# A change to a kernel

A Trainium2 kernel in raw Bass. Each change is traced through the code before it is run; then its result is given, and at the end why.

## The inputs

From the reference program:

~~~python
D_MODEL = 1024
BATCH = 1
SEQ = 256
DEPTH = 1
CHUNK = 64
ATTN_HEADS = 8
ATTN_KV_HEADS = 2
HEAD_DIM = 64
ATTN_WIDTH = ATTN_HEADS * HEAD_DIM
KV_WIDTH = ATTN_KV_HEADS * HEAD_DIM
ATTN_SCALE = HEAD_DIM ** -0.5
IDX_HEADS = 4
IDX_DIM = 64
IDX_ROPE_DIM = 32
IDX_SCALE = (IDX_HEADS ** -0.5) * (IDX_DIM ** -0.5)
IDX_TOPK_MAX = 256
QUERY_BLOCK = 128
POOL_GROUPS = 4
POOL_WINDOWS = (2, 4, 8, 16)
POOL_WIDTH = 512
POOL_GROUP_DIM = POOL_WIDTH // POOL_GROUPS
N_EXPERTS = 32
TOP_K = 4
EXPERT_DIM = D_MODEL
SWIGLU_ALPHA = 1.702
SWIGLU_LIMIT = 7.0
EXPERT_BLOCK = 256
ROPE_THETA = 10000.0
NORM_EPS = 1e-6
IN_SPLITS = (ATTN_WIDTH, KV_WIDTH, KV_WIDTH, IDX_HEADS * IDX_DIM, IDX_DIM, IDX_HEADS, POOL_WIDTH, D_MODEL, D_MODEL)
IN_WIDTH = ATTN_WIDTH + 2 * KV_WIDTH + IDX_HEADS * IDX_DIM + IDX_DIM + IDX_HEADS + POOL_WIDTH + 2 * D_MODEL
kernel_name = "hybrid_dsa_pool_moe_block"
_drawn_inputs = setup_inputs
def setup_inputs(seed: int = 0) -> dict:
    key = jax.random.key(seed)
    ks = jax.random.split(key, 24)
    L = DEPTH
    def normal(k, shape, scale):
        return jax.random.normal(k, shape, jnp.float32) * scale
    x = normal(ks[0], (BATCH, SEQ, D_MODEL), 1.0)
    offsets = jax.random.randint(ks[1], (BATCH, 1), 0, 16, dtype=jnp.int32) * CHUNK
    positions = jnp.arange(SEQ, dtype=jnp.int32)[None, :] + offsets
    return {
        "x": x,
        "positions": positions,
        "norm1_g": 1.0 + normal(ks[2], (L, D_MODEL), 0.05),
        "w_in": normal(ks[3], (L, D_MODEL, IN_WIDTH), D_MODEL ** -0.5),
        "q_norm_g": 1.0 + normal(ks[4], (L, HEAD_DIM), 0.05),
        "k_norm_g": 1.0 + normal(ks[5], (L, HEAD_DIM), 0.05),
        "idx_k_norm_g": 1.0 + normal(ks[6], (L, IDX_DIM), 0.05),
        "idx_k_norm_b": normal(ks[7], (L, IDX_DIM), 0.05),
        "w_branch_attn": normal(ks[8], (L, ATTN_WIDTH, D_MODEL), ATTN_WIDTH ** -0.5),
        "pool_mix_w": normal(ks[9], (L, POOL_GROUPS, POOL_GROUP_DIM, POOL_GROUP_DIM), POOL_GROUP_DIM ** -0.5),
        "pool_scale": 1.0 + normal(ks[10], (L, POOL_WIDTH), 0.05),
        "w_branch_pool": normal(ks[11], (L, POOL_WIDTH, D_MODEL), POOL_WIDTH ** -0.5),
        "w_out": normal(ks[12], (L, D_MODEL, D_MODEL), D_MODEL ** -0.5),
        "norm2_g": 1.0 + normal(ks[13], (L, D_MODEL), 0.05),
        "router_w": normal(ks[14], (L, D_MODEL, N_EXPERTS), D_MODEL ** -0.5),
        "router_b": normal(ks[15], (L, N_EXPERTS), 0.01),
        "w_gate_up": normal(ks[16], (L, N_EXPERTS, D_MODEL, 2 * EXPERT_DIM), D_MODEL ** -0.5),
        "b_gate_up": normal(ks[17], (L, N_EXPERTS, 2 * EXPERT_DIM), 0.02),
        "w_down": normal(ks[18], (L, N_EXPERTS, EXPERT_DIM, D_MODEL), EXPERT_DIM ** -0.5),
        "b_down": normal(ks[19], (L, N_EXPERTS, D_MODEL), 0.02),
    }
def setup_inputs(seed=0):
    import zlib
    import numpy as np
    out = dict(_drawn_inputs(seed))
    spreads = {}
    factors = {'q_norm_g': 2.762, 'b_gate_up': 5.549, 'b_down': 6.459}
    for name, (base, spread) in spreads.items():
        noise = np.random.default_rng([zlib.crc32(name.encode()), seed]).standard_normal(out[name].shape)
        drawn = base * np.exp(spread * noise) if base else spread * noise
        out[name] = __import__('jax').numpy.asarray(drawn.astype(out[name].dtype))
    for name, factor in factors.items():
        out[name] = (out[name] * factor).astype(out[name].dtype)
    return out
~~~

## The kernel

This version passes the check below. Parts that the changes do not touch are left out, as marked.

~~~python
import concourse.bass as bass
from concourse import mybir
from contextlib import ExitStack
P = 128
SEQ = 256
D = 1024
NB = SEQ // P
KC = D // P
HEADS, KV, HD = 8, 2, 64
IH, ID, IROPE = 4, 64, 32
CHUNK = 64
N_SEL = 64
GROUPS, PW = 4, 512
WINDOWS = (2, 4, 8, 16)
E, TOPK = 32, 4
T = 64
PAIRS = E // 2
BANK = 512
# ... lines 19 to 24 left out
K_IDENT, K_TRI, K_ONES, K_IOTA, K_INVF = 0, 128, 256, 384, 448
# ... lines 26 to 28 left out
P_G1, P_PS, P_G2 = 0, 8, 12
P_W = 20
GU_SLOTS, DN_SLOTS = 8, 2
SLOTS = GU_SLOTS + DN_SLOTS
HALVES = 12
PRE_UNITS = 24
UW = 4096
HW = 2048
# ... lines 37 to 48 left out
def block_kernel(nc, x_d, pos_d, w_in, w_a, w_b, w_out, mix_d, router_d, w_gu, w_dn, b_dn,
# ... lines 50 to 55 left out
    with ctx:
        def sb(name, width, dt=f32, parts=P):
            return ctx.enter_context(nc.sbuf_tensor(name, [parts, width], dt))
        def sem(name):
            return ctx.enter_context(nc.semaphore(name))
        def v3(ap, a):
            return ap.rearrange("p (a n) -> p a n", a=a)
# ... lines 63 to 67 left out
        half = [slot[s // 2][:, HW * (s % 2):HW * (s % 2) + HW] for s in range(HALVES)]
# ... lines 69 to 81 left out
        xgT_t, selb = scr[:, 4096:5120], scr[:, 5120:5376]
# ... lines 83 to 86 left out
        cols = sb("cols", P_W)
        bgu_t = sb("bgu", E * KC * 2)
        small = sb("small", 256)
        x_t = sb("x", NB * D)
        xn_t = sb("xn", NB * D)
        posi = sb("posi", NB, i32)
        n_t = sb("n_iter", 1, i32)
        rank_t = sb("rank", NB * E)
        g2_t = sb("g2", KC)
        gat_t = sb("gates", NB * E)
        ident = consts[:, K_IDENT:K_IDENT + P]
        tri = consts[:, K_TRI:K_TRI + P]
        ones = consts[:, K_ONES:K_ONES + P]
        iota = consts[:, K_IOTA:K_IOTA + T]
        invf = consts[:, K_INVF:K_INVF + 32]
        x = v3(x_t[:, :], NB)
        xn = v3(xn_t[:, :], NB)
        hT = v3(hT_t[:, :], KC)
# ... lines 105 to 127 left out
        sel = selb.rearrange("p (b e s) -> p b e s", b=NB, e=2)
        selg = [t.rearrange("p (e d s) -> p e d s", e=2, d=2) for t in selgb]
        rank, gat = v3(rank_t[:, :], NB), v3(gat_t[:, :], NB)
        bgu = bgu_t[:, :].rearrange("p (e c g) -> p e c g", e=E, c=KC)
        bd_sb, gatesT = dsb[0:E, :], selgT[0:E, 0:SEQ]
        rw = v3(selgT[:, 0:KC * E], KC)
        bank = [ctx.enter_context(nc.psum_tensor(f"bank{j}", [P, BANK], f32)) for j in range(8)]
        PAIR_BANKS = [(0, 1), (2, 3), (4, 5)]
        TB = [bank[6], bank[7]]
        GB, DB, TU, XY, SB = bank[0:2], bank[2], [bank[3], bank[6]], bank[4:6], bank[7]
        unit_in = [sem(f"unit_in{s}") for s in range(HALVES)]
        unit_used = [sem(f"unit_used{s}") for s in range(HALVES)]
        gu_in = [sem(f"gu_in{s}") for s in range(GU_SLOTS)]
# ... lines 141 to 147 stand in the diff
        dve_step = sem("dve_step")
        xn_ready = sem("xn_ready")
        t_ready = sem("t_ready")
        t_read = [sem("t_read0"), sem("t_read1")]
        job_ready, job_read = sem("job_ready"), sem("job_read")
        ms_ready, root_ready = sem("ms_ready"), sem("root_ready")
        trig_arg, trig_ready = sem("trig_arg"), sem("trig_ready")
        roped = sem("roped")
        relu_ready, relu_used = sem("relu_ready"), sem("relu_used")
        mixedT_ready = sem("mixedT_ready")
        att_masked, att_exp, prob_ready = sem("att_masked"), sem("att_exp"), sem("prob_ready")
        merged_ready, x2_ready = sem("merged_ready"), sem("x2_ready")
        lg_ready, ex_ready, gates_ready = sem("lg_ready"), sem("ex_ready"), sem("gates_ready")
        n_ready = sem("n_ready")
# ... lines 162 to 167 stand in the diff
        clipped = sem("clipped")
        sig_ready, act_ready = sem("sig_ready"), sem("act_ready")
        up_ready, prod_ready = sem("up_ready"), sem("prod_ready")
        d_done, d_copied = dn_used[1], sem("d_copied")
        JOBS = ["T0", "T1", "S", "X0", "X1", "Y0", "Y1", "Y2", "Y3"]
        done = {j: sem(f"{j}_done") for j in JOBS}
        read = {j: sem(f"{j}_read") for j in JOBS}
        groups = [(C_K, 512), (C_KI, 68), (C_Q, 512), (C_POOL, 512),
                  (C_GA, 512), (C_GA + 512, 512), (C_GP, 512), (C_GP + 512, 512)]
        def pre_unit_src(u):
            if u < 16:
                c0, n = groups[u // 2]
# ... lines 180 to 182 left out
            r = (u - r0) * 2 * P
            return w[r:r + 2 * P, :].rearrange("(k p) n -> p k n", p=P), 2 * D
        def gu_src(e, i):
            return w_gu[bass.ds(e * D + i * 2 * P, 2 * P), :].rearrange("(p k) n -> p (k n)", k=2)
        def dn_src(e, j):
# ... lines 188 to 207 stand in the diff
            def load_gu(i, e):
                sp.dma_start(gu_slot[i][:, :], gu_src(e, i % 4)).then_inc(gu_in[i], 16)
            def load_dn(j, e):
# ... lines 211 to 217 stand in the diff
                pre_unit(u)
            for j in range(DN_SLOTS):
                sp.sem_inc(dn_in[j], 16)
            for s in range(2):
                halves_used(s)
                load_gu(s, 0)
            sp.wait_ge(t_ready, TJ_O + 2)
# ... lines 225 to 228 left out
            sp.wait_ge(job_ready, 2 * (BJ_WA + NB))
# ... lines 230 to 232 left out
            sp.wait_ge(job_ready, 2 * (BJ_WB + NB))
# ... lines 234 to 239 left out
            with sp.Fori(0, n - 1) as it:
                this = sp.snap(2 * (it % PAIRS))
                after = sp.snap(2 * ((it + 1) % PAIRS))
                q = sp.snap(it + 1)
                q2 = sp.snap(2 * it + 2)
                q3 = sp.snap(2 * it + 3)
# ... lines 246 to 254 left out
                for j in range(DN_SLOTS):
                    sp.wait_ge(dn_used[j], q3)
                    load_dn(j, after)
            last = sp.snap(2 * n)
            for j in range(DN_SLOTS):
                sp.wait_ge(dn_used[j], last)
                load_dn(j, E - 1)
            credit = sp.snap(n + 1)
            for j in range(4):
                b, h = j // 2, j % 2
                sp.wait_ge(read[f"Y{j}"], credit)
                sp.dma_start(out_d[b * P:(b + 1) * P, 512 * h:512 * h + 512], x[:, b, 512 * h:512 * h + 512]).then_inc(out_done, 16)
            sp.wait_ge(out_done, 64)
        @block.gpsimd
        def _(pool_e):
            pool_e.wait_ge(unit_in[0], 16)
            pool_e.dma_start(consts[:, P:K_W], consts_d[:, P:K_W]).then_inc(small_in, 16)
            pool_e.dma_start(rows[:, :], rows_d.to_broadcast([P, R_W])).then_inc(small_in, 16)
            pool_e.dma_start(posi[:, :], pos_d).then_inc(small_in, 16)
            pool_e.wait_ge(unit_in[2], 16)
# ... lines 275 to 280 stand in the diff
            pool_e.dma_start(rw, router_d.rearrange("(k p) e -> p k e", p=P)).then_inc(rw_in, 16)
        @block.scalar
        def _(act):
            def root(col, n, which):
                act.wait_ge(ms_ready, which)
                nc.scalar.activation(small[:, col:col + n], small[:, col:col + n], ACT.Sqrt).then_inc(root_ready, 1)
            act.dma_start(ident, consts_d[:, 0:P]).then_inc(ident_in, 16)
            act.dma_start(cols[:, :], cols_d).then_inc(cols_in, 16)
            for s in (*gu_copied, act_ready, d_copied, d_copied, read["T0"], read["T1"], read["S"]):
                act.sem_inc(s, 1)
            for b in range(NB):
                act.wait_ge(x_in[b], 16)
                nc.scalar.activation(xn[:, b, :], x[:, b, :], ACT.Square, accum_out=small[:, 128 + b:129 + b]).then_inc(xn_ready, 1)
# ... lines 294 to 347 left out
            for j in range(2):
                tcopy(TJ_MIX + j, mixedT[:, 2 * j:2 * j + 2, :])
            for b in range(NB):
                tcopy(TJ_O + b, attnT[:, :, b * P:b * P + P])
# ... lines 352 to 358 stand in the diff
                act.wait_ge(xn_ready, NB + 2 * b + 1)
                nc.scalar.activation(xn[:, b, :], x[:, b, :], ACT.Copy, scale=small[:, 128 + b:129 + b]).then_inc(xn_ready, 1)
            for b in range(NB):
                act.wait_ge(lg_ready, b + 1)
                nc.scalar.activation(rr[:, 128 + 32 * b:160 + 32 * b], rr[:, 40 * b:40 * b + E], ACT.Exp,
                                     bias=small[:, 190 + b:191 + b]).then_inc(ex_ready, 1)
            act.wait_ge(gatesT_ready, NB)
            nc.scalar.activation(gatesT, SB[0:E, 0:SEQ], ACT.Copy).then_inc(gatesT_read, 1)
# ... lines 367 to 370 left out
            def sigmoid(count):
                act.wait_ge(clipped, count)
                nc.scalar.activation(sg, gu1[:, :, 0, :], ACT.Sigmoid, scale=ALPHA).then_inc(sig_ready, 1)
            def copy_d(e, count):
                act.wait_ge(d_done, count)
                nc.scalar.activation(dsb[:, 512 * e:512 * e + 512], DB[:, :], ACT.Copy).then_inc(d_copied, 1)
            def pair(q, q1, q2, q3, last):
                act.wait_ge(done["S"], q)
                nc.scalar.activation(selgT, SB[:, :], ACT.Copy).then_inc(read["S"], 1)
                copy_gu(1, q, q2)
                sigmoid(q2)
                copy_d(0, q2)
                if not last:
                    copy_gu(0, q1, q3)
                    sigmoid(q3)
                copy_d(1, q3)
# ... lines 387 to 395 left out
        def _(dve):
            steps = [0]
            def step(ins):
                steps[0] += 1
                ins.then_inc(dve_step, 1)
                dve.wait_ge(dve_step, steps[0])
# ... lines 402 to 407 left out
            def gained(j, c0, b, gain):
                dve.wait_ge(t_ready, j + 1)
                g = cols[:, gain + c0:gain + c0 + 4].unsqueeze(2).to_broadcast([P, 4, P])
                V.tensor_tensor(hT[:, c0:c0 + 4, b * P:b * P + P], v3(TB[j % 2][:, :], 4), g, ALU.mult).then_inc(t_read[j % 2], 1)
            dve.wait_ge(cols_in, 16)
            for j in range(4):
                gained(TJ_X + j, 4 * (j % 2), j // 2, P_G1)
            dve.wait_ge(xn_ready, NB)
# ... lines 416 to 422 left out
            step(V.tensor_scalar(angs[4], angs[2], MAGIC, None, ALU.add))
            step(V.tensor_scalar(angs[2], angs[4], MAGIC, None, ALU.subtract))
            for part in two_pi_parts():
                step(V.scalar_tensor_tensor(out=angs[0], in0=angs[2], scalar=-part, in1=angs[0], op0=ALU.mult, op1=ALU.add))
# ... lines 427 to 437 stand in the diff
                cb = cos[:, :, ::stride].unsqueeze(2).to_broadcast([P, NB, nh, half])
                sb_ = sin[:, :, ::stride].unsqueeze(2).to_broadcast([P, NB, nh, half])
                x1, x2 = src[:, :, :, 0:half], src[:, :, :, half:2 * half]
                t = [r[:, 0:NB * nh * half].rearrange("p (b h n) -> p b h n", b=NB, h=nh) for r in rtmp]
# ... lines 442 to 445 left out
                for o in outs:
                    V.tensor_tensor(o[:, :, :, 0:half], t[0], t[1], ALU.subtract)
                    ins = V.tensor_tensor(o[:, :, :, half:2 * half], t[2], t[3], ALU.add)
# ... lines 449 to 461 left out
            q4 = qq.rearrange("p b (h n) -> p b h n", h=HEADS)
# ... lines 463 to 494 left out
            for b in range(NB):
                nk = P * (b + 1)
                short_read(dve, (TJ_L0, TJ_L1)[b] + 2)
                step(V.tensor_scalar(score[:, b, 0:nk], relu[:, 0, 0:nk], wi3[:, b, 0:1], None, ALU.mult))
                for h in range(1, IH):
                    ins = V.scalar_tensor_tensor(out=score[:, b, 0:nk], in0=relu[:, h, 0:nk], scalar=wi3[:, b, h:h + 1],
# ... lines 501 to 513 left out
            for b in range(NB):
                nk = P * (b + 1)
# ... lines 516 to 529 left out
            for b in range(NB):
                nk = P * (b + 1)
# ... lines 532 to 547 left out
            def gated(j0, b, gate):
                j = j0 + b
                for h in range(2):
                    dve.wait_ge(job_ready, 2 * j + 1 + h)
                    V.tensor_tensor(gate[:, b, 512 * h:512 * h + 512], bank[PAIR_BANKS[j % 3][h]][:, :],
                                    gate[:, b, 512 * h:512 * h + 512], ALU.mult).then_inc(job_read, 1)
            for b in range(NB):
                gated(BJ_WA, b, siga)
            for b in range(NB):
                gated(BJ_WB, b, sigp)
                dve.wait_ge(job_read, 2 * (BJ_WB + b) + 2)
                V.tensor_tensor(siga[:, b, :], siga[:, b, :], sigp[:, b, :], ALU.add).then_inc(merged_ready, 1)
# ... lines 560 to 562 left out
            rex = v3(rr[:, 128:192], NB)
            rwork = v3(rr[:, 512:592], NB)
            msk = v3(rr[:, 640:704], NB)
            gex = v3(rr[:, 704:768], NB)
            notm = v3(rr[:, 768:832], NB)
# ... lines 568 to 583 stand in the diff
                j = TJ_R[b]
                dve.wait_ge(t_ready, j + 1)
                V.scalar_tensor_tensor(out=lgp[:, b, 0:E], in0=TB[j % 2][:, 0:E], scalar=small[:, 128 + b:129 + b],
                                       in1=rows[:, R_RB:R_RB + E], op0=ALU.mult, op1=ALU.add).then_inc(t_read[j % 2], 1)
                dve.wait_ge(t_read[j % 2], j // 2 + 1)
                step(V.max(out=tops[:, 8 * b:8 * b + 8], in_=lgp[:, b, 0:E]))
                step(V.memset(tops[:, 8 * b + TOPK:8 * b + 8], PAD))
                step(V.match_replace(out=rwork[:, b, :], in_to_replace=tops[:, 8 * b:8 * b + 8], in_values=lgp[:, b, :], imm_value=REPL))
# ... lines 592 to 619 stand in the diff
            for r in (2, 3):
                step(V.scalar_tensor_tensor(out=small[:, 223:224], in0=cnt, scalar=float(r * T), in1=small[:, 223:224], op0=ALU.is_gt, op1=ALU.add))
            V.tensor_scalar(n_t[:, :], small[:, 223:224], float(PAIRS), float(PAIRS), ALU.mult, ALU.add).then_inc(n_ready, 1)
            dve.wait_ge(n_ready, 1)
            def make_gates():
                dve.wait_ge(ex_ready, 2)
                step(V.tensor_tensor(gex, rex, msk, ALU.mult))
                step(V.tensor_reduce(out=small[:, 220:222], in_=gex, op=ALU.add, axis=AX))
                step(V.reciprocal(small[:, 220:222], small[:, 220:222]))
                V.tensor_tensor(gat, gex, small[:, 220:222].unsqueeze(2).to_broadcast([P, NB, E]), ALU.mult).then_inc(gates_ready, 1)
                dve.wait_ge(gates_ready, 1)
            def take_xgT(count):
                for h in range(2):
# ... lines 633 to 640 stand in the diff
                    g = gat[:, b, bass.ds(2 * p, 2)].unsqueeze(2).unsqueeze(2).to_broadcast([P, 2, 2, T])
                    V.tensor_tensor(selg[b], sel[:, b, :, :].unsqueeze(2).to_broadcast([P, 2, 2, T]),
                                    g, ALU.mult).then_inc(selg_ready, 1)
                rk = rank[:, :, bass.ds(2 * p, 2)]
                V.tensor_scalar(rk, rk, float(T), None, ALU.subtract).then_inc(rank_down, 1)
                dve.wait_ge(selg_ready, made2)
                dve.wait_ge(rank_down, made)
                dve.wait_ge(done["X1"], made)
# ... lines 649 to 651 left out
            def swiglu(e, expert, cnt, cnt1):
                for h in range(2):
                    dve.wait_ge(done[f"T{h}"], cnt)
                    bias = bgu[:, bass.ds(expert, 1), 4 * h:4 * h + 4, :].rearrange("p e c g -> p (e c) g")
                    V.tensor_tensor(gu1[:, 4 * h:4 * h + 4, :, :], v4(TU[h][:, :], 4, 2),
                                    bias.unsqueeze(3).to_broadcast([P, 4, 2, T]), ALU.add).then_inc(read[f"T{h}"], 1)
                for h in range(2):
                    dve.wait_ge(read[f"T{h}"], cnt1)
# ... lines 660 to 663 left out
                V.scalar_tensor_tensor(out=up1, in0=up1, scalar=1.0, in1=gu1[:, :, 0, :],
                                       op0=ALU.add, op1=ALU.mult).then_inc(prod_ready, 1)
                dve.wait_ge(prod_ready, cnt)
                dve.wait_ge(sig_ready, cnt)
                V.tensor_tensor(actT[e], up1, sg, ALU.mult).then_inc(act_ready, 1)
                dve.wait_ge(act_ready, cnt1)
            def add_to_x(count):
                for j in range(4):
                    b, h = j // 2, j % 2
# ... lines 673 to 679 stand in the diff
                    take_xgT(q1)
                swiglu(1, 2 * here + 1, q2, q3)
# ... lines 682 to 701 stand in the diff
            MM = nc.tensor.matmul
            for j in range(DN_SLOTS):
                pe.sem_inc(dn_used[j], 1)
            tj = [0]
            def t_job(j):
                assert j == tj[0], (j, tj[0])
                tj[0] += 1
                if j >= 2:
                    pe.wait_ge(t_read[j % 2], j // 2)
                return TB[j % 2]
            def transposes(j, srcs):
                dst = t_job(j)
                for k, s in enumerate(srcs):
                    ins = nc.tensor.transpose(dst[:, k * P:k * P + P], s, ident)
                ins.then_inc(t_ready, 1)
            def unit(u):
                s = u % HALVES
                pe.wait_ge(unit_in[s], 16 * (u // HALVES + 1))
                return half[s]
            def free_unit(u, ins):
                ins.then_inc(unit_used[u % HALVES], 1)
            def free_banks(j):
                if j >= 3:
                    pe.wait_ge(job_read, 2 * (j - 2))
            def projection(j, between=None):
                free_banks(j)
                n = groups[j][1]
                for half in range(2):
                    u = 2 * j + half
                    w = v3(unit(u)[:, 0:4 * n], 4)
                    for b in range(NB):
                        for k in range(4):
# ... lines 734 to 736 left out
                            if between is not None and (half, b, k) == (0, 0, 1):
                                between()
                        if between is not None and (half, b) == (0, 0):
                            short_read(pe, TJ_X + 4)
                        if half == 0 and b == 1:
# ... lines 742 to 750 stand in the diff
                for k in range(nk):
                    for at, call in between:
                        if k == at:
                            call()
                    u = u0 + k // 2
                    w = v3(unit(u)[:, :], 2)
                    for h in range(2):
                        ins = MM(bank[PAIR_BANKS[j % 3][h]][:, :], lhs[:, k, b * P:b * P + P], w[:, k % 2, 512 * h:512 * h + 512],
                                 start=k == 0, stop=k == nk - 1)
                        if k == nk - 1:
# ... lines 761 to 792 stand in the diff
            transposes(TJ_K, [kdup[:, b, kv, :] for b in range(NB) for kv in range(KV)])
            pe.wait_ge(roped, 3)
            transposes(TJ_QI, [kvqi[:, b, 256 + P * g:256 + P * g + P] for b in range(NB) for g in range(2)])
            transposes(TJ_KI, [kidup[:, b, :] for b in range(NB)])
            short_read(pe, TJ_KI + 1)
            for b in range(NB):
                nk = P * (b + 1)
                for par in range(2):
                    dst = t_job((TJ_L0, TJ_L1)[b] + par)
# ... lines 802 to 806 left out
                    ins.then_inc(t_ready, 1)
# ... lines 808 to 813 left out
            for b in range(NB):
                nk = P * (b + 1)
                per = BANK // nk
                for g in range(HEADS // per):
                    dst = t_job((TJ_S0 if b == 0 else TJ_S1) + g)
# ... lines 819 to 835 left out
            for j in range(2):
                dst = t_job(TJ_MIX + j)
# ... lines 838 to 843 left out
            for b in range(NB):
                dst = t_job(TJ_O + b)
# ... lines 846 to 852 left out
                ins.then_inc(t_ready, 1)
            for j in range(2):
                dst = t_job(TJ_POOL + j)
# ... lines 856 to 858 left out
                ins.then_inc(t_ready, 1)
            for b in range(NB):
                branch(b, BJ_WA, 16, 4, attnT)
            short_read(pe, TJ_POOL + 2)
            for b in range(NB):
                branch(b, BJ_WB, 18, 4, pooledT)
            def turn_merged(b):
# ... lines 866 to 904 stand in the diff
                        for b in range(NB):
                            ins = MM(XY[h][:, k * P:k * P + P], xn[:, b, c0:c0 + 2 * P - 1:2], selb[:, b * P:b * P + P],
                                     start=b == 0, stop=b == NB - 1)
                    ins.then_inc(done[f"X{h}"], 1)
            def gates_turned():
                pe.wait_ge(gates_ready, 1)
                for b in range(NB):
                    MM(SB[0:E, b * P:b * P + P], gat[:, b, :], ident, start=True, stop=True).then_inc(gatesT_ready, 1)
            def bias():
                pe.wait_ge(gatesT_read, 1)
                pe.wait_ge(bd_in, 16)
                for j in range(4):
                    b, h = j // 2, j % 2
                    pe.wait_ge(read[f"X{h}"] if b == 0 else read[f"Y{h}"], 1)
                    MM(XY[h][:, :], gatesT[:, b * P:b * P + P], bd_sb[:, 512 * h:512 * h + 512],
                       start=True, stop=True).then_inc(done[f"Y{j}"], 1)
            def scatter(freed, freed_by, own, turned, copied):
                pe.wait_ge(d_copied, copied)
                pe.wait_ge(read["S"], turned)
# ... lines 924 to 943 left out
            def gate_up(e, landed, copied, taken, between):
                for h in range(2):
                    pe.wait_ge(gu_copied[h], copied)
                for k in range(KC):
                    s = 4 * e + k // 2
                    if e == 0 and k % 4 == 0:
                        pe.wait_ge(read[f"X{k // 4}"], taken)
                    if k % 2 == 0:
                        pe.wait_ge(gu_in[s], landed)
                    for h in range(2):
                        for g in range(2):
                            c0 = HW * (k % 2) + D * g + 512 * h
                            ins = MM(GB[h][T * g:T * g + T, :], xgT[:, k, T * e:T * e + T],
                                     gu_slot[s][:, c0:c0 + 512], start=k == 0, stop=k == KC - 1)
                    if k % 2 == 1:
                        ins.then_inc(gu_used[s], 1)
                    for at, call in between:
                        if k == at:
                            call()
            def turn(copied, freed):
                for h in range(2):
                    pe.wait_ge(gu_copied[h], copied)
                    pe.wait_ge(read[f"T{h}"], freed)
                    for k in range(4):
                        c0 = 512 * h + k
                        ins = nc.tensor.transpose(TU[h][:, k * P:k * P + P], gu_sb[:, c0:c0 + 4 * P - 3:4], ident)
                    ins.then_inc(done[f"T{h}"], 1)
# ... lines 971 to 981 left out
            def pair(count, turn_no, y, last):
                q, q1 = count(turn_no + 0), count(turn_no + 1)
                q2, q3, q4 = count(2 * turn_no), count(2 * turn_no + 1), count(2 * turn_no + 2)
                in1, in2 = count(16 * turn_no), count(16 * turn_no + 16)
# ... lines 986 to 992 stand in the diff
                down(0, 1, dn_a, q2, q2)
                if not last:
                    gate_up(0, in2, q3, q1, ())
                down(1, 0, dn_b, q3, q3)
                if not last:
                    turn(q4, q3)
# ... lines 999 to 1008 stand in the diff
            with pe.Fori(2, n) as it:
                pair(pe.snap, it, scatter_before, False)
            pair(pe.snap, n, scatter_before, True)
            scatter(pe.snap(n + 0), "Y", pe.snap(n + 1), pe.snap(n + 1), pe.snap(2 * n + 2))
# ... lines 1013 to 1028 left out
def kernel(**inputs):
# ... lines 1030 to 1036 left out
    cols = np.concatenate([a["norm1_g"].reshape(KC, P).T, a["pool_scale"].reshape(GROUPS, P).T,
# ... lines 1038 to 1054 left out
~~~

## The check

Each version is built for the chip and then run in the instruction-level simulator with its race detector on. The run must end, and the outputs must be finite and agree with the reference within bounds. A version can fail by a data race, a semaphore race, a deadlock, NaN or inf, wrong values, a read of memory that it has not written, or a refusal by the build. The simulator fills memory that was never written with NaN and refuses most reads of bytes that still belong to an earlier tile.

## Change 1, to the kernel above

~~~diff
--- before.py
+++ after.py
@@ -141,7 +141,7 @@
         gu_used = [sem(f"gu_used{s}") for s in range(GU_SLOTS)]
         dn_in = [sem(f"dn_in{j}") for j in range(DN_SLOTS)]
         dn_used = [sem(f"dn_used{j}") for j in range(DN_SLOTS)]
-        bgu_in, turned_ready, turned_read = sem("bgu_in"), sem("turned_ready"), sem("turned_read")
+        bgu_in, g2_in, turned_ready, turned_read = sem("bgu_in"), sem("g2_in"), sem("turned_ready"), sem("turned_read")
         x_in = [sem("x_in0"), sem("x_in1")]
         ident_in, cols_in, small_in, late_in = sem("ident_in"), sem("cols_in"), sem("small_in"), sem("late_in")
         rw_in, bd_in = sem("rw_in"), sem("bd_in")
@@ -162,6 +162,7 @@
         chosen_ready = sem("chosen_ready")
         gatesT_ready, gatesT_read = sem("gatesT_ready"), sem("gatesT_read")
         out_done = sem("out_done")
+        count_ready, count_read = sem("count_ready"), sem("count_read")
         sel_ready, selg_ready, rank_down = sem("sel_ready"), sem("selg_ready"), sem("rank_down")
         gu_done = [gu_used[3], gu_used[7]]
         gu_copied = [sem(f"gu_copied{h}") for h in range(2)]
@@ -188,20 +189,27 @@
             return w_dn[bass.ds(e * D + j * 4 * P, 4 * P), :].rearrange("(p k) n -> p (k n)", k=4)
         (TJ_X, TJ_K, TJ_QI, TJ_KI, TJ_L0, TJ_L1, TJ_Q, TJ_MIX, TJ_POOL, TJ_S0, TJ_S1,
          TJ_P0, TJ_P1, TJ_O, TJ_M, TJ_H2, TJ_R, TJ_RANK) = (
-            0, 4, 5, 6, 7, 9, 11, 25, 29, 13, 15, 19, 21, 27, 31, (35, 39), (37, 41), (38, 42))
+            0, 4, 5, 6, 7, 9, 11, 25, 29, 13, 15, 19, 21, 27, 31, ((35, 36), (38, 40)), (37, 41), (39, 42))
         BJ_WA, BJ_WB, BJ_WO = 8, 10, 12
         def short_read(eng, n):
             eng.wait_ge(t_read[0], (n + 1) // 2)
             eng.wait_ge(t_read[1], n // 2)
-        PRE_TURNS = PRE_UNITS // HALVES
+        LAST_OF_BRANCH = {17: 2 * (BJ_WA + NB), 19: 2 * (BJ_WB + NB), 23: 2 * (BJ_WO + NB)}
         block = ctx.enter_context(nc.Block())
         @block.sync
         def _(sp):
             sp.dma_start(x[:, 0, :], x_d[0:P, :]).then_inc(x_in[0], 16)
+            def unit_free(u):
+                if u < 16 and u % 2 == 1:
+                    sp.wait_ge(job_ready, u + 1)
+                elif u in LAST_OF_BRANCH:
+                    sp.wait_ge(job_ready, LAST_OF_BRANCH[u])
+                else:
+                    sp.wait_ge(unit_used[u % HALVES], u // HALVES + 1 if u % 2 == 0 else 1)
             def pre_unit(u):
                 s = u % HALVES
                 if u >= HALVES:
-                    sp.wait_ge(unit_used[s], u // HALVES)
+                    unit_free(u - HALVES)
                 src, w = pre_unit_src(u)
                 k = 4 if u < 16 else 2
                 sp.dma_start(v3(half[s][:, 0:w], k), src).then_inc(unit_in[s], 16)
@@ -211,7 +219,7 @@
                 sp.dma_start(dn_slot[j][:, :], dn_src(e, j)).then_inc(dn_in[j], 16)
             def halves_used(s):
                 for u in (2 * s, 2 * s + 1):
-                    sp.wait_ge(unit_used[u], PRE_TURNS)
+                    unit_free(HALVES + u)
             pre_unit(0)
             sp.dma_start(x[:, 1, :], x_d[P:2 * P, :]).then_inc(x_in[1], 16)
             for u in range(1, PRE_UNITS):
@@ -275,6 +283,10 @@
             pool_e.dma_start(bands_t, bands_d).then_inc(late_in, 16)
             pool_e.dma_start(mixw, mix_d.rearrange("g c d -> c g d")).then_inc(late_in, 16)
             pool_e.dma_start(bgu_t[:, :], bgu_d).then_inc(bgu_in, 16)
+            for k in range(2):
+                for m in range(2):
+                    pool_e.dma_start(g2_t[64 * m:64 * m + 64, k:KC:2],
+                                     cols_d[k:P:2, P_G2 + m:P_G2 + KC:2], allow_slow_non_contiguous=True).then_inc(g2_in, 16)
             pool_e.wait_ge(t_ready, TJ_M + 4)
             pool_e.dma_start(bd_sb, b_dn).then_inc(bd_in, 16)
             pool_e.wait_ge(merged_ready, NB)
@@ -352,7 +364,7 @@
             for j in (0, 2):
                 tcopy(TJ_M + j, hT[:, 0:4, (j // 2) * P:(j // 2) * P + P])
             for b in range(NB):
-                act.wait_ge(x2_ready, b + 1)
+                act.wait_ge(x2_ready, 2 * b + 2)
                 nc.scalar.activation(xn[:, b, :], x[:, b, :], ACT.Square, accum_out=small[:, 128 + b:129 + b]).then_inc(xn_ready, 1)
                 root(128 + b, 1, 4 + b)
                 act.wait_ge(root_ready, 10 + 2 * b - 2)
@@ -427,11 +439,6 @@
             V.tensor_scalar(angs[1], angs[0], 3.1415925, -3.1415925, ALU.min, ALU.max).then_inc(trig_arg, 1)
             step(V.scalar_tensor_tensor(out=angs[4], in0=angs[0], scalar=-1.0, in1=angs[0], op0=ALU.mult, op1=ALU.max))
             V.tensor_scalar(angs[3], angs[4], -1.0, TWO_PI / 4, ALU.mult, ALU.add).then_inc(trig_arg, 1)
-            dve.wait_ge(turned_ready, 1)
-            V.tensor_copy(bgu_t[:, :].rearrange("p (e j k g) -> p e j k g", e=E, j=2, k=4),
-                          bank[4][:, :].rearrange("p (k e j g) -> p e j k g", k=4, e=E, j=2)).then_inc(turned_read, 1)
-            V.tensor_copy(g2_t[:, :].rearrange("p (j k) -> p j k", k=2), bank[5][:, 0:KC].rearrange("p (k j) -> p j k", k=2)).then_inc(turned_read, 1)
-            dve.wait_ge(turned_read, 2)
             cos = v3(cos_t, NB)
             sin = v3(sin_t, NB)
             def rope(src, outs, nh, half, stride):
@@ -568,16 +575,13 @@
             first_cnt, first_off = rr[:, 832:864], rr[:, 864:896]
             tops = small[:, 204:220]
             iota4 = iota.unsqueeze(1).unsqueeze(1).to_broadcast([P, NB, 2, T])
-            def residual(b):
+            def residual(b, h):
                 j = BJ_WO + b
-                for h in range(2):
-                    dve.wait_ge(job_ready, 2 * j + 1 + h)
-                    V.tensor_tensor(x[:, b, 512 * h:512 * h + 512], bank[PAIR_BANKS[j % 3][h]][:, :],
-                                    x[:, b, 512 * h:512 * h + 512], ALU.add).then_inc(job_read, 1)
-                dve.wait_ge(job_read, 2 * j + 2)
+                dve.wait_ge(job_ready, 2 * j + 1 + h)
+                V.tensor_tensor(x[:, b, 512 * h:512 * h + 512], bank[PAIR_BANKS[j % 3][h]][:, :],
+                                x[:, b, 512 * h:512 * h + 512], ALU.add).then_inc(job_read, 1)
+                dve.wait_ge(job_read, 2 * j + 1 + h)
                 dve.sem_inc(x2_ready, 1)
-                for g in range(2):
-                    gained(TJ_H2[b] + g, 4 * g, b, P_G2)
             def choose(b):
                 dve.wait_ge(xn_ready, NB + 2 * b + 1)
                 root_and_reciprocal(128 + b, 1, 1.0 / D, 4 + b)
@@ -592,28 +596,40 @@
                 V.tensor_scalar(msk[:, b, :], rwork[:, b, 0:E], -3.395e38, None, ALU.is_lt).then_inc(chosen_ready, 1)
                 V.tensor_scalar(small[:, 190 + b:191 + b], tops[:, 8 * b:8 * b + 1], -1.0, None, ALU.mult).then_inc(lg_ready, 1)
                 dve.wait_ge(chosen_ready, b + 1)
-            residual(0)
+            residual(0, 0)
+            residual(0, 1)
+            for g in range(2):
+                gained(TJ_H2[0][g], 4 * g, 0, P_G2)
             step(V.memset(lgp[:, :, E:E + 8], PAD))
             choose(0)
             step(V.tensor_scalar(notm[:, 0, :], msk[:, 0, :], -BIG_RANK, BIG_RANK, ALU.mult, ALU.add))
+            residual(1, 0)
+            gained(TJ_H2[1][0], 0, 0, P_G2)
             j = TJ_RANK[0]
             dve.wait_ge(t_ready, j + 1)
-            V.tensor_tensor(rank[:, 0, :], TB[j % 2][:, 0:E], notm[:, 0, :], ALU.add)
+            step(V.tensor_tensor(rank[:, 0, :], TB[j % 2][:, 0:E], notm[:, 0, :], ALU.add))
             V.tensor_copy(first_cnt, TB[j % 2][:, P:P + E])
             V.tensor_scalar(first_off, TB[j % 2][:, P:P + E], BIG_RANK, None, ALU.add).then_inc(t_read[j % 2], 1)
             dve.wait_ge(t_read[j % 2], j // 2 + 1)
-            residual(1)
+            def first_sel(b):
+                r = rank[:, b, 0:2].unsqueeze(2).to_broadcast([P, 2, T])
+                V.tensor_tensor(sel[:, b, :, :], iota.unsqueeze(1).to_broadcast([P, 2, T]), r, ALU.is_equal).then_inc(sel_ready, 1)
+            first_sel(0)
+            residual(1, 1)
+            gained(TJ_H2[1][1], 4, 0, P_G2)
             choose(1)
             step(V.scalar_tensor_tensor(out=notm[:, 1, :], in0=msk[:, 1, :], scalar=-BIG_RANK, in1=first_off, op0=ALU.mult, op1=ALU.add))
             j = TJ_RANK[1]
             dve.wait_ge(t_ready, j + 1)
-            step(V.tensor_tensor(rank[:, 1, :], TB[j % 2][:, 0:E], notm[:, 1, :], ALU.add))
+            V.tensor_tensor(rank[:, 1, :], TB[j % 2][:, 0:E], notm[:, 1, :], ALU.add).then_inc(t_read[j % 2], 1)
+            dve.wait_ge(t_read[j % 2], j // 2 + 1)
+            first_sel(1)
             def make_sel(p):
                 r = rank[:, :, bass.ds(2 * p, 2)].unsqueeze(3).to_broadcast([P, NB, 2, T])
                 V.tensor_tensor(sel, iota4, r, ALU.is_equal).then_inc(sel_ready, 1)
-            make_sel(0)
-            V.tensor_tensor(first_cnt, TB[j % 2][:, P:P + E], first_cnt, ALU.add).then_inc(t_read[j % 2], 1)
-            dve.wait_ge(t_read[j % 2], j // 2 + 1)
+            dve.wait_ge(count_ready, 1)
+            V.tensor_tensor(first_cnt, TU[0][:, 0:E], first_cnt, ALU.add).then_inc(count_read, 1)
+            dve.wait_ge(count_read, 1)
             cnt = small[:, 222:223]
             step(V.tensor_reduce(out=cnt, in_=first_cnt, op=ALU.max, axis=AX))
             step(V.tensor_scalar(small[:, 223:224], cnt, float(T), None, ALU.is_gt))
@@ -633,8 +649,8 @@
                     dve.wait_ge(done[f"X{h}"], count)
                     g = g2_t[:, 4 * h:4 * h + 4].unsqueeze(2).to_broadcast([P, 4, P])
                     V.tensor_tensor(xgT[:, 4 * h:4 * h + 4, :], v3(XY[h][:, :], 4), g, ALU.mult).then_inc(read[f"X{h}"], 1)
-            def scale_gates(p, made, made2, turned):
-                dve.wait_ge(sel_ready, made)
+            def scale_gates(p, sels, made, made2, turned):
+                dve.wait_ge(sel_ready, sels)
                 if turned is not None:
                     dve.wait_ge(done["S"], turned)
                 for b in range(NB):
@@ -673,7 +689,7 @@
                     dve.wait_ge(done[f"Y{j}"], count)
                     V.tensor_tensor(x[:, b, 512 * h:512 * h + 512], XY[h][:, :], x[:, b, 512 * h:512 * h + 512],
                                     ALU.add).then_inc(read[f"Y{j}"], 1)
-            def pair(here, after, after2, q, q1, q2, q3, q4, last):
+            def pair(here, after, after2, sels, q, q1, q2, q3, q4, last):
                 add_to_x(q)
                 copy_gu(1, q)
                 if not last:
@@ -682,20 +698,25 @@
                 if not last:
                     copy_gu(0, q1)
                     swiglu(0, 2 * after, q3, q4)
-                    scale_gates(after, q1, q4, q)
+                    scale_gates(after, sels, q1, q4, q)
                     make_sel(after2)
+            dve.wait_ge(g2_in, 64)
             take_xgT(1)
             make_gates()
-            scale_gates(0, 1, 2, None)
+            scale_gates(0, 2, 1, 2, None)
             make_sel(1)
             copy_gu(0, 1)
+            dve.wait_ge(turned_ready, 1)
+            V.tensor_copy(bgu_t[:, :].rearrange("p (e j k g) -> p e j k g", e=E, j=2, k=4),
+                          DB[:, :].rearrange("p (k e j g) -> p e j k g", k=4, e=E, j=2)).then_inc(turned_read, 1)
+            dve.wait_ge(turned_read, 1)
             swiglu(0, 0, 1, 2)
-            pair(0, 1, 2, 1, 2, 2, 3, 4, False)
+            pair(0, 1, 2, 3, 1, 2, 2, 3, 4, False)
             n = dve.value_load(n_t[0:1, 0:1], min_val=PAIRS, max_val=4 * PAIRS)
             with dve.Fori(1, n - 1) as it:
-                pair(dve.snap(it % PAIRS), dve.snap((it + 1) % PAIRS), dve.snap((it + 2) % PAIRS), dve.snap(it + 1),
+                pair(dve.snap(it % PAIRS), dve.snap((it + 1) % PAIRS), dve.snap((it + 2) % PAIRS), dve.snap(it + 3), dve.snap(it + 1),
                      dve.snap(it + 2), dve.snap(2 * it + 2), dve.snap(2 * it + 3), dve.snap(2 * it + 4), False)
-            pair(PAIRS - 1, None, None, n, None, dve.snap(2 * n), dve.snap(2 * n + 1), None, True)
+            pair(PAIRS - 1, None, None, None, n, None, dve.snap(2 * n), dve.snap(2 * n + 1), None, True)
             add_to_x(dve.snap(n + 1))
         @block.tensor
         def _(pe):
@@ -742,9 +763,6 @@
                             free_unit(u, ins)
                         if half == 1:
                             ins.then_inc(job_ready, 1)
-                    if half == 1:
-                        pe.wait_ge(job_ready, 2 * j + 2)
-                        pe.sem_inc(unit_used[u % HALVES], 1)
             def branch(b, j0, u0, nk, lhs, between=()):
                 j = j0 + b
                 free_banks(j)
@@ -761,32 +779,22 @@
                             ins.then_inc(job_ready, 1)
                     if b == NB - 1 and k % 2 == 1 and k < nk - 1:
                         free_unit(u, ins)
-                if b == NB - 1:
-                    pe.wait_ge(job_ready, 2 * (j0 + NB))
-                    pe.sem_inc(unit_used[(u0 + nk // 2 - 1) % HALVES], 1)
             pe.wait_ge(ident_in, 16)
             def turn_x(b):
                 pe.wait_ge(x_in[b], 16)
                 for g in range(2):
                     transposes(TJ_X + 2 * b + g, [x[:, b, (4 * g + k) * P:(4 * g + k + 1) * P] for k in range(4)])
-            def turn_tables():
+            def turn_biases():
                 pe.wait_ge(bgu_in, 16)
-                pe.wait_ge(cols_in, 16)
                 for k in range(4):
                     for g in range(4):
-                        MM(bank[4][32 * g:32 * g + 32, k * P:k * P + P], ident[:, k::4],
-                           bgu_t[:, :].rearrange("p (e j c g) -> p e j c g", e=E, j=2, c=4)[:, :, :, g, :],
-                           start=True, stop=True)
-                for k in range(2):
-                    for g in range(2):
-                        ins = MM(bank[5][64 * g:64 * g + 64, 4 * k:4 * k + 4], ident[:, k::2], cols[:, P_G2 + g:P_G2 + g + 7:2],
+                        ins = MM(DB[32 * g:32 * g + 32, k * P:k * P + P], ident[:, k::4],
+                                 bgu_t[:, :].rearrange("p (e j c g) -> p e j c g", e=E, j=2, c=4)[:, :, :, g, :],
                                  start=True, stop=True)
                 ins.then_inc(turned_ready, 1)
-                pe.wait_ge(turned_read, 2)
             turn_x(0)
             short_read(pe, TJ_X + 2)
             projection(0, lambda: turn_x(1))
-            turn_tables()
             for j in range(1, 4):
                 projection(j)
             pe.wait_ge(roped, 1)
@@ -866,39 +874,79 @@
                 pe.wait_ge(merged_ready, b + 1)
                 for g in range(2):
                     transposes(TJ_M + 2 * b + g, [siga[:, b, (4 * g + k) * P:(4 * g + k + 1) * P] for k in range(4)])
-            def turn_x2(b):
-                pe.wait_ge(x2_ready, b + 1)
-                for g in range(2):
-                    transposes(TJ_H2[b] + g, [x[:, b, (4 * g + k) * P:(4 * g + k + 1) * P] for k in range(4)])
+            def turn_x2(b, halves):
+                for g in halves:
+                    pe.wait_ge(x2_ready, 2 * b + g + 1)
+                    transposes(TJ_H2[b][g], [x[:, b, (4 * g + k) * P:(4 * g + k + 1) * P] for k in range(4)])
             turn_merged(0)
             short_read(pe, TJ_M + 2)
             msk = v3(rr[:, 640:704], NB)
-            def router(b):
+            def router(b, halves):
                 pe.wait_ge(rw_in, 16)
-                dst = t_job(TJ_R[b])
-                short_read(pe, TJ_H2[b] + 2)
-                for k in range(KC):
-                    ins = MM(dst[:, 0:E], hT[:, k, b * P:b * P + P], rw[:, k, :], start=k == 0, stop=k == KC - 1)
-                ins.then_inc(t_ready, 1)
+                j = TJ_R[b]
+                for g in halves:
+                    if g == 0:
+                        pe.wait_ge(t_read[j % 2], j // 2)
+                    else:
+                        t_job(j)
+                    pe.wait_ge(t_read[TJ_H2[b][g] % 2], TJ_H2[b][g] // 2 + 1)
+                    for k in range(4 * g, 4 * g + 4):
+                        ins = MM(TB[j % 2][:, 0:E], hT[:, k, 0:P], rw[:, k, :], start=k == 0, stop=k == KC - 1)
+                if g == 1:
+                    ins.then_inc(t_ready, 1)
             def ranks(b):
                 pe.wait_ge(chosen_ready, b + 1)
                 dst = t_job(TJ_RANK[b])
-                MM(dst[:, 0:E], tri, msk[:, b, :], start=True, stop=True)
-                MM(dst[:, P:P + E], ones, msk[:, b, :], start=True, stop=True).then_inc(t_ready, 1)
+                if b == 0:
+                    MM(dst[:, 0:E], tri, msk[:, b, :], start=True, stop=True)
+                    MM(dst[:, P:P + E], ones, msk[:, b, :], start=True, stop=True).then_inc(t_ready, 1)
+                else:
+                    MM(dst[:, 0:E], tri, msk[:, b, :], start=True, stop=True).then_inc(t_ready, 1)
+                    MM(TU[0][:, 0:E], ones, msk[:, b, :], start=True, stop=True).then_inc(count_ready, 1)
+            def gather_first(h):
+                pe.wait_ge(sel_ready, 1)
+                pe.wait_ge(xn_ready, 2 * NB)
+                for k in range(4):
+                    c0 = (4 * h + k) // 2 * 2 * P + k % 2
+                    MM(XY[h][:, k * P:k * P + P], xn[:, 0, c0:c0 + 2 * P - 1:2], selb[:, 0:P], start=k == 0, stop=False)
+            def gather_rest():
+                pe.wait_ge(sel_ready, 2)
+                pe.wait_ge(xn_ready, 3 * NB)
+                for h in range(2):
+                    for k in range(4):
+                        c0 = (4 * h + k) // 2 * 2 * P + k % 2
+                        ins = MM(XY[h][:, k * P:k * P + P], xn[:, 1, c0:c0 + 2 * P - 1:2], selb[:, P:2 * P], start=False, stop=k == 3)
+                    ins.then_inc(done[f"X{h}"], 1)
             branch(0, BJ_WO, 20, 8, hT, ((4, lambda: turn_merged(1)),))
             short_read(pe, TJ_M + 4)
-            branch(1, BJ_WO, 20, 8, hT, ((2, lambda: turn_x2(0)), (4, lambda: router(0))))
-            ranks(0)
-            turn_x2(1)
-            router(1)
+            free_banks(BJ_WO + 1)
+            for h in range(2):
+                for k in range(KC):
+                    if h == 0 and k == 4:
+                        turn_x2(0, (0, 1))
+                    if h == 1 and k == 0:
+                        router(0, (0, 1))
+                    if h == 1 and k == 3:
+                        turn_x2(1, (0,))
+                    if h == 1 and k == 6:
+                        ranks(0)
+                    u = 20 + k // 2
+                    ins = MM(bank[PAIR_BANKS[(BJ_WO + 1) % 3][h]][:, :], hT[:, k, P:2 * P],
+                             v3(unit(u)[:, :], 2)[:, k % 2, 512 * h:512 * h + 512], start=k == 0, stop=k == KC - 1)
+                    if k == KC - 1:
+                        ins.then_inc(job_ready, 1)
+                    elif h == 1 and k % 2 == 1:
+                        free_unit(u, ins)
+            router(1, (0,))
+            turn_x2(1, (1,))
+            gather_first(0)
+            router(1, (1,))
+            gather_first(1)
             ranks(1)
-            pe.wait_ge(job_read, 2 * (BJ_WO + NB))
-            pe.wait_ge(xn_ready, 3 * NB)
             def gather(count, freed):
                 pe.wait_ge(sel_ready, count)
-                if freed is not None:
-                    for h in range(2):
-                        pe.wait_ge(read[f"Y{2 + h}"], freed)
+                for h in range(2):
+                    pe.wait_ge(read[f"Y{2 + h}"], freed)
                 for h in range(2):
                     for k in range(4):
                         c0 = (4 * h + k) // 2 * 2 * P + k % 2
@@ -986,7 +1034,7 @@
                 dn_a, dn_b = count(32 * turn_no), count(32 * turn_no + 16)
                 between = [(1, lambda: y(q, q2)), (3, lambda: gates_by_slot(q, q2))]
                 if not last:
-                    between.append((5, lambda: gather(q1, q)))
+                    between.append((5, lambda: gather(count(turn_no + 2), q)))
                 gate_up(1, in1, q2, None, between)
                 down(0, 0, dn_a, q2, q2)
                 turn(q3, q2)
@@ -999,10 +1047,12 @@
                 down(1, 1, dn_b, q3, q3)
             def scatter_before(q, q2):
                 scatter(q, "X", q, q, q2)
-            gather(1, None)
-            gate_up(0, 16, 1, 1, [(2, gates_turned)])
+            gather_rest()
+            gate_up(0, 16, 1, 1, [(3, gates_turned), (5, turn_biases)])
             short_read(pe, TJ_RANK[1] + 1)
+            pe.wait_ge(count_read, 1)
             turn(2, 1)
+            pe.wait_ge(turned_read, 1)
             pair(int, 1, lambda q, q2: bias(), False)
             pe.wait_ge(n_ready, 1)
             n = pe.value_load(n_t[0:1, 0:1], min_val=PAIRS, max_val=4 * PAIRS)
~~~

### Trace

1. Hunks in order.
 - Semaphores `g2_in`, `count_ready`, `count_read` are added.
 - The job numbers `TJ_H2` and `TJ_RANK` change.
 - `LAST_OF_BRANCH` and `unit_free` replace PE increments of `unit_used` for some units.
 - Pool gains four DMAs into `g2_t`.
 - ACT waits `x2_ready` at 2b+2.
 - DVE drops the early table copies, splits `residual` by half, adds `first_sel`, reads the count from `TU[0]` (bank 3), shifts the `sel_ready` waits and copies biases from `DB` (bank 2).
 - PE drops `turn_tables`, splits `router`, `turn_x2` and `gather`, and unrolls the last branch with h outermost.

2. Weight halves: does every wait in `unit_free` have its increments?
 - Projection unit 2j+1 ends with `job_ready` at 2j+2 = u+1, so units 1, 3, ..., 15 are right.
 - Even units below 12 wait for 1; units 12 and 14 wait for 2, their slot's second increment.
 - Units 16 and 18 are freed at k = 1 of their branches, giving slots 4 and 6 the value 2.
 - Units 17, 19, 23 wait for `job_ready` 20, 24, 28. Jobs 8 to 13 add two each to 16, so these mark the ends of jobs 9, 11, 13.
 - In the unrolled branch, `elif h == 1 and k % 2 == 1` frees 20, 21, 22. Slots 8 and 10 reach 2. Unit 21 is slot 9, whose unit 9 no longer increments, so `else 1` fits.
 - The increments sit on matmuls, which the Trainium skill (TensorE: Matmul & The Clock Gate) says complete in program order. This closes.

3. `g2_t`: is the DMA the same permutation? The old matmul gave out[64g+i, 4k+j] = cols[2i+k, 12+g+2j], copied to column 2j+k. The new one writes `g2_t[64 * m:64 * m + 64, k:KC:2]` from `cols_d[k:P:2, P_G2 + m:P_G2 + KC:2]`, which is row 64m+i, column k+2j from row k+2i, column 12+m+2j. For m = 1 the source columns are 13, 15, 17, 19, four of them. All 128 x 8 elements are named once. Dim 0 is the partition on the SBUF side. Four completions make 64, and `dve.wait_ge(g2_in, 64)` precedes `take_xgT(1)`, the first read. `allow_slow_non_contiguous` is a builder argument not otherwise printed; nothing contradicts it.

4. TB jobs: is PE order the assert's order? At h=0, k=4 come 35, 36; h=1, k=0 gives 37; k=3 gives 38; k=6 gives 39. Then 40 in `turn_x2(1, (1,))`, 41 in `router(1, (1,))`, 42 in `ranks(1)`. The sequence holds, and so do DVE's `t_ready` waits in the order 35, 36, 37, 38, 39, 40, 41, 42.

5. `router(1, (0,))` writes TB[1] before `t_job(41)`. Is that bank free? It waits `t_read[1]` >= 20. Odd jobs 1 to 39 are 20, so job 39 has been read, by `first_off` and the two DVE ops ahead of it. It then waits `t_read[0]` >= 20 for job 38's gained data. Job 40 goes to TB[0], leaving the open sum in TB[1] alone. The second half waits `t_read[0]` >= 21, job 40. For `router(0)` the values are 18 and 19, jobs 35 and 36. These agree.

6. `gained(TJ_H2[1][0], 0, 0, P_G2)` writes row block 1 into columns 0:P of `hT`. Does it destroy something still read? Branch 1 reads P:2P. Router 0's reads precede job 38 on PE, and the write waits `t_ready` 39. The second half writes chunks 4 to 7 while the first router half reads chunks 0 to 3. Router now reads `hT[:, k, 0:P]` for both blocks, which matches.

7. Deadlock through the unrolled branch.
 - PE at k=4 needs `x2_ready` 1 and 2: residual(0,0) and (0,1) need `job_ready` 25, 26, given by branch 0.
 - At h=1, k=3 it needs 3: DVE runs choose(0) on job 37 and then residual(1,0), needing `job_ready` 27, given at h=0, k=7. choose(0) needs `xn_ready` 3, ACT's square after `x2_ready` 2.
 - At k=6 it needs `chosen_ready` 1, already due.
 - Then `x2_ready` 4 follows `job_ready` 28; before it DVE needs only job 39 and first_sel(0).
 - choose(1) needs job 41 and `xn_ready` 5, whose square waits 4 from residual(1,1). No cycle appears.

8. Gather split. `gather_first` puts `start=k == 0` in each XY bank. Do columns for k = 1, 2, 3 add stale sums? The Trainium skill (PSUM — Partial Sum Buffer) states that first_mm clears the bits of the whole bank on the written quadrants; M is 128, so all four. The later columns are disjoint and overwrite; `gather_rest` accumulates. No other start falls in banks 4 and 5 between: jobs 40 to 42 use 6 and 7, the second count matmul uses 3. The operands are ready: `sel_ready` 1 covers b=0 columns 0:128 of selb, and `xn_ready` 4 is the ACT copy of block 0 (2, then 3 square, 4 copy). The rest waits 2 and 6.

9. Removed `pe.wait_ge(job_read, 2 * (BJ_WO + NB))`: who protects the banks?
 - Banks 4 and 5 (job 11): DVE waited `job_read` 24 before reaching first_sel(0), so `sel_ready` 1 covers them.
 - Banks 0 and 1: `x2_ready` 2 follows `job_read` 26.
 - Bank 2: `x2_ready` 3 follows 27, before `turn_biases`.
 - Bank 3: `chosen_ready` 2 lies after residual(1,1)'s wait for 28, before the count matmul.
 - Within the branch DVE reads bank 2 only after h=0 finished there, while PE fills bank 3.

10. Count: `TU[0][:, 0:E]` is read after `count_ready` 1. PE waits `count_read` 1 before `turn(2, 1)` rewrites bank 3. One PSUM input and one SBUF input make the add legal. `first_cnt` was finished under the `t_read` wait for 20.

11. `sel_ready` values: the first selections give 1 and 2; make_sel(1) gives 3; turn t's make_sel gives t+3. PE's turn-1 gather waits 3, turn 2 waits 4. DVE's scale_gates waits 2, then 3, then it+3, so it=1 waits 4. Does make_sel(1) overwrite selb too early? scale_gates first waits `done["X1"]` >= 1, incremented at the end of `gather_rest`. first_sel(1) touches only block 1. `rank[:, 0]` is stepped and `rank[:, 1]` waits `t_read[0]` 22, the 22nd even job, before first_sel reads it.

12. Biases: PE writes DB at k=5 of gate_up(0), after `bgu_in`. It needs `read["X1"]` at k=4, from take_xgT(1), and gates at k=3, from make_gates after it. DVE reaches the `turned_ready` wait after copy_gu(0,1), which gate_up's end allows without the bias copy. The copy overwrites `bgu_t` after the matmuls that read it. `turned_read` 1 gates both swiglu and PE's first pair, so `down` does not reach DB early. `gates_turned` writes bank 7 after job 41 was read.

13. The removed early waits on `turned_ready` and `turned_read` also ordered DVE's rope work after projection 0, and PE's projections 1 to 3 after DVE's trigonometry. The rope lines around them are partly left out; the printed banks 4 and 5 are simply unused then, and `bgu_t` and `g2_t` have no printed reader that early.

14. No failing access was found. The riskiest is the XY accumulation opened early without a start on columns 1 to 3; `start=k == 0` with its bank-wide clear, plus `sel_ready` 1 and `xn_ready` 4, closes it. A pass is forecast, with residual doubt in the left-out lines and the DMA argument.

Verdict before the run: it passes the check (chance of passing: 85 in 100).

### Result

The version passed the check. It also gave the right result on a Trainium2 chip.

## Why change 1 passed

A near version deadlocked:

~~~text
DeadlockException: Deadlock detected!
simulate(): machine quiescent with 6 timeline(s) still parked — deadlock:
  Core 0: DVE waits for an instruction of its own.
  The program has branches, so an instruction said to be still to come may never run.
  Core 0: DVE is stuck at I-1070 (EventSemaphore, just before kernel.py:658): sel_ready (Sem186) is 5 and must be >= 6. DVE I-1089 (TensorTensor, kernel.py:629) adds 1 on each pass of its loop, and DVE is stuck in that loop at I-1070.
[cut]
~~~

From that version to this one:

~~~diff
--- before.py
+++ after.py
@@ -690,5 +690,5 @@
                     V.tensor_tensor(x[:, b, 512 * h:512 * h + 512], XY[h][:, :], x[:, b, 512 * h:512 * h + 512],
                                     ALU.add).then_inc(read[f"Y{j}"], 1)
-            def pair(here, after, after2, q, q1, q2, q3, q4, last):
+            def pair(here, after, after2, sels, q, q1, q2, q3, q4, last):
                 add_to_x(q)
                 copy_gu(1, q)
@@ -699,5 +699,5 @@
                     copy_gu(0, q1)
                     swiglu(0, 2 * after, q3, q4)
-                    scale_gates(after, q2, q1, q4, q)
+                    scale_gates(after, sels, q1, q4, q)
                     make_sel(after2)
             dve.wait_ge(g2_in, 64)
@@ -712,10 +712,10 @@
             dve.wait_ge(turned_read, 1)
             swiglu(0, 0, 1, 2)
-            pair(0, 1, 2, 1, 2, 2, 3, 4, False)
+            pair(0, 1, 2, 3, 1, 2, 2, 3, 4, False)
             n = dve.value_load(n_t[0:1, 0:1], min_val=PAIRS, max_val=4 * PAIRS)
             with dve.Fori(1, n - 1) as it:
-                pair(dve.snap(it % PAIRS), dve.snap((it + 1) % PAIRS), dve.snap((it + 2) % PAIRS), dve.snap(it + 1),
+                pair(dve.snap(it % PAIRS), dve.snap((it + 1) % PAIRS), dve.snap((it + 2) % PAIRS), dve.snap(it + 3), dve.snap(it + 1),
                      dve.snap(it + 2), dve.snap(2 * it + 2), dve.snap(2 * it + 3), dve.snap(2 * it + 4), False)
-            pair(PAIRS - 1, None, None, n, None, dve.snap(2 * n), dve.snap(2 * n + 1), None, True)
+            pair(PAIRS - 1, None, None, None, n, None, dve.snap(2 * n), dve.snap(2 * n + 1), None, True)
             add_to_x(dve.snap(n + 1))
         @block.tensor
~~~

The riskiest point is the count on `sel_ready`. Two `first_sel` calls now replace the one `make_sel(0)`, so every later count rises by one. `make_sel(1)` gives 3, the first `pair` gives 4, and loop trip `it` waits before its own `make_sel` adds one, with it+3 available. `scale_gates(after, sels, q1, q4, q)` asks for exactly that: 3 in the first `pair`, then `it + 3`. PE's `gather(count(turn_no + 2), q)` asks for the same number, turn 2 waiting for 4.

The near version passed `q2` instead, which is 2 in the first `pair` and `2 * it + 2` in the loop. At it=1 it waits for 4 and has 4; its `make_sel` gives 5. At it=2 it waits for 6 and only 5 exist. The message says this: `sel_ready` "is 5 and must be >= 6", with the only named increment later in the same DVE loop. The deciding rule, from the code and the message, is that an in-order engine cannot wait for an increment it issues only after that wait.

The early XY sums also hold. `start=k == 0` clears the bank's bits on the written quadrants, as the skill page on PSUM states, so later columns overwrite.

The trace in hindsight. Step 11 decided it: of its values 2, 3 and it+3, recounted against the increments, the near version has the same 2 but passed 2 and `2 * it + 2` for the other two. Steps 4 and 5 recount correctly too: jobs 35 to 42 run in order, and the `t_read` waits are 18 and 19 for router 0, then 20, 20 and 21 for router 1. Step 13 rested partly on left-out rope lines, and step 3 on a builder argument printed nowhere else, `allow_slow_non_contiguous`. The simulator pass settles both for the check; the chip run settles the result there.

To carry over. When a change splits one semaphore increment into two before a loop, recount every wait on that semaphore, on each engine, through at least the second loop trip. A step of two per trip against one increment per trip can agree once and then hang.
